# A change to a kernel

A Trainium2 kernel in Tile. Each change is traced through the code before it is run; then its result is given, and at the end why.

## The inputs

From the reference program:

~~~python
D_MODEL = 1024
BATCH = 1
SEQ = 1024
DEPTH = 1
DEC_BATCH = 8
DEC_SEQ = 1
PAST_LEN = 1024
PAGE_SIZE = 128
RW_HEADS = 8
RW_HEAD_DIM = 64
RW_WIDTH = RW_HEADS * RW_HEAD_DIM
DECAY_LORA = 64
AAA_LORA = 64
GATE_LORA = 128
RW_COLS = 3 * RW_WIDTH + DECAY_LORA + AAA_LORA + GATE_LORA
RW_SPLITS = (RW_WIDTH, 2 * RW_WIDTH, 3 * RW_WIDTH, 3 * RW_WIDTH + DECAY_LORA,
             3 * RW_WIDTH + DECAY_LORA + AAA_LORA)
GN_EPS = 64e-5
SWA_HEADS = 8
SWA_KV_HEADS = 2
SWA_GROUPS = SWA_HEADS // SWA_KV_HEADS
SWA_HEAD_DIM = 64
SWA_Q = SWA_HEADS * SWA_HEAD_DIM
SWA_KV = SWA_KV_HEADS * SWA_HEAD_DIM
WINDOW = 128
BLOCK = 128
ROPE_THETA = 500000.0
ROPE_DIM = SWA_HEAD_DIM // 4
MEM_LEN = 256
MEM_HEADS = 4
MEM_HEAD_DIM = 128
MEM_WIDTH = MEM_HEADS * MEM_HEAD_DIM
N_BRANCH = 3
D_FF = 4 * D_MODEL
NORM_EPS = 1e-5
IN_COLS = RW_COLS + SWA_Q + 2 * SWA_KV + MEM_WIDTH + N_BRANCH * D_MODEL
kernel_name = 'hybrid_rwkv7_swa_sink_memxattn_decode_step'
F32 = jnp.float32
~~~

The reference program's inputs, by name, type and shape:

~~~text
x_prompt: float32 [1, 1024, 1024]
x_sample: float32 [8, 1, 1024]
state_rwkv: float32 [1, 8, 8, 64, 64]
state_rwkv_shift: float32 [1, 8, 1792]
cache_swa_k: float32 [1, 8, 128, 2, 64]
cache_swa_v: float32 [1, 8, 128, 2, 64]
cache_mem_k: float32 [1, 8, 256, 4, 128]
cache_mem_v: float32 [1, 8, 256, 4, 128]
mem_prompt: float32 [1, 256, 1024]
norm_mix: float32 [1, 1024]
w_in: float32 [1, 1024, 6144]
rw_mu: float32 [1, 1792]
rw_w0: float32 [1, 512]
rw_w2: float32 [1, 64, 512]
rw_a0: float32 [1, 512]
rw_a2: float32 [1, 64, 512]
rw_g2: float32 [1, 128, 512]
rw_k_k: float32 [1, 512]
rw_k_a: float32 [1, 512]
rw_r_k: float32 [1, 8, 64]
rw_ln_w: float32 [1, 512]
rw_ln_b: float32 [1, 512]
q_norm: float32 [1, 64]
k_norm: float32 [1, 64]
swa_sinks: float32 [1, 8]
mem_norm: float32 [1, 1024]
w_mem_kv: float32 [1, 1024, 1024]
xq_norm: float32 [1, 128]
xk_norm: float32 [1, 128]
w_br_a: float32 [1, 512, 1024]
w_br_b: float32 [1, 512, 1024]
w_br_c: float32 [1, 512, 1024]
w_out: float32 [1, 1024, 1024]
norm_ffn: float32 [1, 1024]
w_up: float32 [1, 1024, 4096]
w_down: float32 [1, 4096, 1024]
~~~

## The kernel

This version passes the check below. Parts that the changes do not touch are left out, as marked.

~~~python
from contextlib import ExitStack
import numpy as np
import concourse.bass as bass
import concourse.tile as tile
from concourse import mybir
from concourse._compat import with_exitstack
F32 = mybir.dt.float32
F32R = mybir.dt.float32r
I32 = mybir.dt.int32
AF = mybir.ActivationFunctionType
ALU = mybir.AluOpType
AX = mybir.AxisListType
PSUM = bass.MemoryType.PSUM
DRAM = bass.MemoryType.DRAM
P = 128
T = 1024
NS = 8
NT = T + NS
D = 1024
KT = D // P
GR = [(0, 384), (384, 384), (768, 264)]
TT = [(i * P, P) for i in range(8)] + [(T, NS)]
# ... lines 23 to 25 left out
CH = 64
NC_ = T // CH
NEG = -1.0e30
HALF_E = 0.3032653298563167
# ... lines 30 to 33 left out
C_MU, C_W0, C_A0, C_KK, C_KA, C_RK, C_LW, C_LB, C_FN, C_QN, C_KN, C_XN, C_N = (
    0, 14, 18, 22, 26, 30, 34, 38, 42, 50, 51, 52, 53)
def consts():
    ident = np.eye(P, dtype=np.float32)
# ... lines 38 to 41 left out
    gmask = np.concatenate([half, half], axis=0)
# ... lines 43 to 47 left out
    hsel = np.zeros((P, 2), np.float32)
    hsel[:64, 0] = 1.0
    hsel[64:, 1] = 1.0
    bd = np.zeros((P, P), np.float32)
# ... lines 52 to 56 left out
    cs, sn = np.cos(ang).astype(np.float32), np.sin(ang).astype(np.float32)
# ... lines 58 to 64 left out
    xinit = np.zeros((P, 8, 32), np.float32)
# ... lines 66 to 78 left out
def tile_step(ctx, tc, I, O):
    nc = tc.nc
    V, A, G, PE, SY = nc.vector, nc.scalar, nc.gpsimd, nc.tensor, nc.sync
    cnt = [0]
    def mark(n):
        if MARK is not None:
            MARK.append((n, nc.get_next_instruction_name()))
    def mk(pool, tag, shape, dt=F32, bufs=1):
        cnt[0] += 1
        return pool.tile(list(shape), dt, name=f"{tag}_{cnt[0]}", tag=tag, bufs=bufs)
    cp = ctx.enter_context(tc.tile_pool(name="cp", bufs=1, reuse_waits="tile"))
    ring = ctx.enter_context(tc.tile_pool(name="ring", bufs=1, reuse_waits="tile"))
# ... lines 91 to 93 left out
    dr = ctx.enter_context(tc.tile_pool(name="dr", bufs=1, space=DRAM))
    def mm_bank(shape=(P, 512)):
        return mk(pm, "mm", shape, bufs=3)
    def sm_bank(shape=(P, 512)):
        return mk(pm, "sm", shape, bufs=3)
    def cp_bank(shape=(P, 512)):
        return mk(pm, "cp", shape, bufs=2)
# ... lines 101 to 105 left out
    def rsqrt(v, y, t):
        V.tensor_scalar(y.bitcast(I32), v.bitcast(I32), 1, None, op0=ALU.logical_shift_right)
        V.tensor_scalar(y.bitcast(I32), y.bitcast(I32), -1.0, MAGIC, op0=ALU.mult, op1=ALU.add)
        for _ in range(3):
            V.tensor_tensor(t, y, y, ALU.mult)
            V.scalar_tensor_tensor(t, t, -0.5, v, ALU.mult, ALU.mult)
            V.scalar_tensor_tensor(y, t, 1.5, y, ALU.add, ALU.mult)
# ... lines 113 to 117 left out
    ident = const("c_ident", [P, P])
# ... lines 119 to 137 left out
    def wpiece(src, a, n, pool=None, tag="w", hbufs=2, eng=V):
        st = mk(ring, "wst", [P, a, n], F32, 2)
# ... lines 140 to 148 left out
    def dense(out, ws, xs, first=True, last=True):
        n = len(ws)
        for k in range(n):
# ... lines 152 to 154 left out
            end = PE.matmul(out, lhsT=wl, rhs=xh, start=False, stop=last and k == n - 1)
# ... lines 156 to 161 left out
    sp = start.enter_context(tc.tile_pool(name="start", bufs=1, reuse_waits="tile"))
    def norm_tile(pool, xt, rows, gain, on_act, put, bufs=3):
# ... lines 164 to 186 left out
    for i, (c0, n) in enumerate(TT):
        xt = mk(sp, "xin", [P, D], F32, 9)
# ... lines 189 to 194 left out
    for i, (c0, n) in enumerate(TT):
# ... lines 196 to 205 left out
    def col(c):
        return pv[:, c:c + 1]
    hsel = const("c_hsel", [P, 2])
    evs = [None, None]
    def slices(c0, evac):
        if not hold and evs[0] is not None:
            hold.append((evs[0],))
        w = wpiece(w_in[:, :, c0:c0 + P], KT, P, eng=G)
        for g, (s, n) in enumerate(GR):
            b = mm_bank([P, n])
            for ks in (range(0, 3), range(3, 6), range(6, KT)):
                dense(b, [(w[0][:, k], w[1][:, k]) for k in ks], [(h[g][0][:, k], h[g][1][:, k]) for k in ks],
                      first=ks[0] == 0, last=ks[-1] == KT - 1)
                if ks[-1] == KT - 1:
                    op = evac(g, s, n, b)
                yield
        evs[:] = evs[1], op
    def flush(gen):
        for _ in gen:
# ... lines 225 to 238 stand in the diff
        for q in range(2):
            b = (sm_bank, cp_bank)[q]([P, 4, P])
            for k in range(4):
                PE.transpose(b[:, k, :n], xt[:n, (4 * q + k) * P:(4 * q + k + 1) * P], ident[:n, :n])
            A.activation(xr[:, 4 * q:4 * q + 4, :n], b[:, :, :n], AF.Copy)
        G.dma_start(xT_d[:, :, c0:c0 + n].rearrange("k p n -> p k n"), xr[:, :, :n])
    start.close()
    gate_d = mk(dr, "gate", [24, P, NT])
    mark('gatedef')
    todo = list(range(24))
    def gate():
        mark('gates')
        i = todo.pop(0)
        def evac(g, s, w, b):
            gt = mk(hp, "gt", [P, w], F32, 2)
            op = A.activation(gt, b, AF.Tanh, scale=0.5)
            G.dma_start(gate_d[i, :, s:s + w], gt)
            return op
        for _ in slices(G0 + i * P, evac):
            yield
            mark('gates')
    def gates(n):
        for _ in range(min(n, len(todo))):
            flush(gate())
    mark('rwinit')
    oa_d = mk(dr, "oa", [4, P, NT])
    zs_d = mk(dr, "zs", [12, P, NT])
    a_d = mk(dr, "amat", [8, 16, 2, 32, 32])
    x_d = mk(dr, "xmat", [8, 16, 2, 32, 32])
    svec_d = mk(dr, "svec", [6, NS, 512])
    ys_d = mk(dr, "ysmp", [NS, 512])
    rw, rwa = ExitStack(), ExitStack()
    ra = rwa.enter_context(tc.tile_pool(name="rwkva", bufs=1, reuse_waits="tile"))
    rk = rw.enter_context(tc.tile_pool(name="rwkvk", bufs=1, side="right", reuse_waits="tile"))
# ... lines 273 to 279 left out
    gmask = mk(rk, "gmask", [P, P])
    SY.dma_start(gmask, I["c_gmask"])
    bd = mk(rk, "bd", [P, P])
    SY.dma_start(bd, I["c_bd"])
    xinit = mk(ra, "xinit", [P, 8, 32])
    SY.dma_start(xinit, I["c_xinit"])
    wa = mk(ra, "wa", [P, 512])
    SY.dma_start(wa[0:64], I["rw_w2"][0])
    SY.dma_start(wa[64:128], I["rw_a2"][0])
    g2 = mk(rk, "g2", [P, 512])
    SY.dma_start(g2, I["rw_g2"][0])
    hw0 = mk(rk, "hw0", [P, 12])
    V.tensor_scalar(hw0[:, 0:8], pv[:, C_W0:C_W0 + 8], 0.5, None, op0=ALU.mult)
    V.tensor_scalar(hw0[:, 8:12], pv[:, C_KA:C_KA + 4], -1.0, 1.0, op0=ALU.mult, op1=ALU.add)
    one64 = mk(rk, "one64", [P, CH])
    V.memset(one64, 1.0)
    bvs = mk(cp, "bvs", [P, 4, NS])
    gs = mk(cp, "gs", [P, 4, NS])
    states = [[mk(rk, f"st{j}{i}", [P, P]) for i in range(2)] for j in range(4)]
    for j in range(4):
        for i in range(2):
            G.memset(states[j][i], 0.0)
    def rw_proj(mt, out):
        z = mk(ra, "z", [P, NT + 1])
# ... lines 304 to 306 left out
        yield from slices(mt * P, evac)
        G.tensor_copy(zl[:, :, mt], z[:, T:T + 9])
        V.tensor_tensor(out[:, 0:T], z[:, 0:T], z[:, 1:T + 1], ALU.subtract)
        V.tensor_tensor(out[:, T:NT], shT[:, :, mt], z[:, T + 1:NT + 1], ALU.subtract)
        V.scalar_tensor_tensor(out, out, col(C_MU + mt), z[:, 1:NT + 1], ALU.mult, ALU.add)
    mark('lora proj')
    wd = mk(ra, "wd", [P, NT])
    flush(rw_proj(12, wd))
    A.activation(wd[0:64], wd[0:64], AF.Tanh)
    sg = mk(rk, "sg", [P, NT])
    flush(rw_proj(13, sg))
    A.activation(sg, sg, AF.Tanh, scale=0.5)
    V.tensor_scalar(sg, sg, 0.5, 0.5, op0=ALU.mult, op1=ALU.add)
# ... lines 320 to 326 stand in the diff
            SY.dma_start(zs_d[mt], zs)
    flush(pair_proj(0))
    mark('mem')
    mem_ = ExitStack()
    sp = mem_.enter_context(tc.tile_pool(name="mem", bufs=1, side="right", reuse_waits="tile"))
    def put_mem(t):
        def put(b, q):
            o = (slice(None), slice(4 * q, 4 * q + 4), slice(t * P, t * P + P))
            A.activation(hm[0][o], b, AF.Copy)
            V.tensor_tensor(hm[1][o], b, hm[0][o].bitcast(F32), ALU.subtract)
        return put
    gmem = mk(sp, "gmem", [P, D])
    SY.dma_start(gmem, I["mem_norm"][0].partition_broadcast(P))
    hm = (mk(sp, "hmh", [P, KT, 256], F32R), mk(sp, "hml", [P, KT, 256], F32R))
    for t in range(2):
        xt = mk(sp, "xin", [P, D], F32, 2)
        SY.dma_start(xt, I["mem_prompt"][0, t * P:(t + 1) * P, :])
        norm_tile(sp, xt, P, gmem, t == 0, put_mem(t), 2)
# ... lines 345 to 349 left out
    for hf in range(2):
        bb = [mm_bank(), mm_bank()]
        for kp in range(4):
            w = wpiece(wkv[:, 2 * kp:2 * kp + 2, hf * 512:hf * 512 + 512], 2, 512)
            for mt in range(2):
                ms = slice(mt * P, mt * P + P)
                dense(bb[mt], [(hm[0][:, 2 * kp + k, ms], hm[1][:, 2 * kp + k, ms]) for k in range(2)],
                      [(w[0][:, k], w[1][:, k]) for k in range(2)], first=kp == 0, last=kp == 3)
        for mt in range(2):
            if hf == 0:
                sq = mk(sp, "msq", [P, 4, P])
                A.activation(sq, bb[mt].rearrange("p (a b) -> p a b", a=4), AF.Square)
                ss = mk(sp, "mss", [P, 3, 4])
                V.tensor_reduce(ss[:, 0], sq, AX.X, ALU.add)
                V.tensor_scalar(ss[:, 0], ss[:, 0], 1.0 / P, 1e-5, op0=ALU.mult, op1=ALU.add)
                rsqrt(ss[:, 0], ss[:, 1], ss[:, 2])
                mkn = mk(sp, "mkn", [P, 4, P], F32, 2)
                V.tensor_tensor(mkn, bb[mt].rearrange("p (a b) -> p a b", a=4),
                                ss[:, 1].unsqueeze(2).to_broadcast([P, 4, P]), ALU.mult)
                V.tensor_tensor(mkn, mkn, xkg.unsqueeze(1).to_broadcast([P, 4, P]), ALU.mult)
                G.dma_start(O[6][0, 0, mt * P:(mt + 1) * P], mkn)
                G.dma_start(mk_d[mt], mkn)
            else:
                mvt = mk(sp, "mvt", [P, 512], F32, 2)
                A.activation(mvt, bb[mt], AF.Copy)
# ... lines 375 to 608 stand in the diff
    xs_d = mk(dr, "xsd", [NS, 512])
    ms_ = ExitStack()
    xa = ms_.enter_context(tc.tile_pool(name="xatta", bufs=1, reuse_waits="tile"))
    xs, xsqs = mk(xa, "xs", [P, NS, 4]), mk(xa, "xsqs", [P, NS, 4])
    def xhead(hd):
        mark(f'X{hd}')
        xg = mk(xa, "xg", [P, NT])
        xsq = mk(xa, "xsq", [P, NT])
        xh, xl = mk(xa, "xh", [P, NT], F32R, 4), mk(xa, "xl", [P, NT], F32R, 4)
        def evac(g, s, n, b):
            A.activation(xsq[:, s:s + n], b, AF.Square)
            return A.activation(xg[:, s:s + n], b, AF.Copy, scale=col(C_XN))
        in_proj(X0 + hd * P, evac)
        A.activation(xh, xg, AF.Copy)
        V.tensor_tensor(xl, xg, xh.bitcast(F32), ALU.subtract)
        G.tensor_copy(xs[:, :, hd], xg[:, T:NT])
        G.tensor_copy(xsqs[:, :, hd], xsq[:, T:NT])
        sb = sm_bank([P, 8])
        for i in range(8):
            PE.matmul(sb[:, i:i + 1], lhsT=xsq[:, i * P:(i + 1) * P], rhs=ones, start=True, stop=True)
        sn = mk(xa, "xsn", [P, 4, 8], F32, 4)
        V.tensor_scalar(sn[:, 0], sb, 1.0 / P, 1e-5, op0=ALU.mult, op1=ALU.add)
        rsqrt(sn[:, 0], sn[:, 1], sn[:, 2])
        V.tensor_scalar(sn[:, 1], sn[:, 1], P ** -0.5, None, op0=ALU.mult)
# ... lines 633 to 643 stand in the diff
    zlt = mk(rp, "zlt", [9 * NRT, P])
    V.tensor_copy(zlt, b)
    G.dma_start(O[3].rearrange("a b (t p) -> (a b t) p", p=P), zlt[0:NRT])
    G.dma_start(O[9].rearrange("a b (t p) -> (a b t) p", p=P), zlt[NRT:])
    rw.close()
    smp_ = ExitStack()
    xm = smp_.enter_context(tc.tile_pool(name="xsmp", bufs=1, side="right", reuse_waits="tile"))
    xp = ms_.enter_context(tc.tile_pool(name="xattb", bufs=1, side="right", reuse_waits="tile"))
    def xunit(hd, u, xh, xl, sn):
        mark(f'XA{hd}')
        b = cp_bank([P, 2, 256])
        for a in range(2):
            ts = slice((2 * u + a) * P, (2 * u + a + 1) * P)
            pins[0] = dense(b[:, a], [(xh[:, ts], xl[:, ts])], [(mkT[0][:, hd], mkT[1][:, hd])])
        mx = mk(xp, "mx", [P, 4, 2], F32, 6)
        pins[1] = V.tensor_reduce(mx[:, 0], b, AX.X, ALU.max)
        V.tensor_tensor(mx[:, 1], mx[:, 0], sn[:, 3, 2 * u:2 * u + 2], ALU.mult)
        e = mk(xp, "e", [P, 2, 256], F32, 5)
        for a in range(2):
            A.activation(e[:, a], b[:, a], AF.Exp, bias=mx[:, 1, a:a + 1], scale=sn[:, 1, 2 * u + a:2 * u + a + 1],
# ... lines 664 to 670 left out
        for mt in range(2):
# ... lines 672 to 685 left out
    def skewed(units, lag=(0, 1, 2)):
# ... lines 687 to 700 left out
    for mt in range(2):
# ... lines 702 to 713 left out
    def rwkv_sample():
# ... lines 715 to 751 left out
        Y = mk(xm, "kc", [NS, 512], F32, 5)
        SY.dma_start(Y, ys_d)
        st = mk(xm, "gst", [NS, 8, 6])
        ag = mk(xm, "gag", [NS, 8, 2])
# ... lines 756 to 758 left out
        vv = mk(xm, "gvv", [NS, 3, 8])
        V.tensor_scalar(vv[:, 0], ag[:, :, 1], 64e-5, None, op0=ALU.add)
        rsqrt(vv[:, 0], vv[:, 1], vv[:, 2])
        for i in range(8):
            ys = Y[:, i * 64:i * 64 + 64]
# ... lines 764 to 781 left out
    def xsample():
# ... lines 783 to 788 left out
        sb = sm_bank([32, 1])
        PE.matmul(sb, lhsT=xsqs.rearrange("p b h -> p (b h)"), rhs=ones, start=True, stop=True)
        sv = mk(xm, "xssv", [32, 8])
# ... lines 792 to 814 left out
        for mt in range(2):
# ... lines 816 to 820 left out
        A.activation(es, b, AF.Exp, bias=sv[:, 4:5], scale=sv[:, 1:2], accum_out=sv[:, 5:6])
# ... lines 822 to 826 left out
        for mt in range(2):
# ... lines 828 to 846 left out
    def both():
        r, x = rwkv_sample(), xsample()
        for _ in r:
# ... lines 850 to 853 left out
        for _ in x:
# ... lines 855 to 867 left out
    bp = sw.enter_context(tc.tile_pool(name="swab", bufs=1, side="right", reuse_waits="tile"))
# ... lines 869 to 883 left out
        for hh in (0, 64):
# ... lines 885 to 889 left out
    def head_norm(sq, ntile, post):
        sb = sm_bank([P, 9, 2])
        for i, (c0, n) in enumerate(TT[:ntile]):
            PE.matmul(sb[:n, i], lhsT=sq[:, c0:c0 + n], rhs=hsel, start=True, stop=True)
        sn = mk(bp, "sn", [P, 3, 9, 2], F32, 2)
# ... lines 895 to 906 left out
    sn = head_norm(ksq, 9, 1.0)
    for q in range(3):
        tl = TT[4 * q:4 * q + 4]
        c0, n = tl[0][0], sum(w for _, w in tl)
# ... lines 911 to 952 left out
    for i, nm in enumerate(("cache_swa_k", "cache_swa_v")):
# ... lines 954 to 957 left out
    def qtile(j):
# ... lines 959 to 965 left out
        sn = head_norm(qsq, 8, 0.125)
# ... lines 967 to 1025 left out
    def qunits():
        tiles = [qtile(0)]
        for j in range(4):
            if j < 3:
                tiles.append(qtile(j + 1))
            else:
                flush(smp)
                swe.close()
                ep.append(early.enter_context(tc.tile_pool(name="branch", bufs=1, reuse_waits="tile")))
# ... lines 1035 to 1098 left out
        A.activation(s, s, AF.Exp, bias=rw_[:, 5:6], accum_out=rw_[:, 6:7])
# ... lines 1100 to 1139 left out
    def split_out(pool, d, x=""):
        oh, ol = [mk(pool, f"o{c}{x}", [P, 4, NT], F32R) for c in "hl"]
        for j in range(4):
            mark('split')
            st = mk(ring, "wst", [P, NT], F32, 2)
# ... lines 1145 to 1163 left out
    for i, (d, nm, gi) in enumerate(((oc_d, "w_br_c", 16), (oa_d, "w_br_a", 0), (ob_d, "w_br_b", 8))):
# ... lines 1165 to 1190 left out
    def sbuf(name, side=None):
        st = ctx.enter_context(ExitStack())
        return st, st.enter_context(tc.tile_pool(name=name, bufs=1, side=side, reuse_waits="tile"))
    pz = ctx.enter_context(tc.tile_pool(name="pz", bufs=1, space=PSUM))
    cb = [sbuf("cb0")[1], None]
    pp = sbuf("pp")[1]
# ... lines 1197 to 1200 left out
    def parts(t):
# ... lines 1202 to 1246 left out
    def second_norm(p):
# ... lines 1248 to 1252 left out
        sn = mk(wo1, "sn", [N3, 3, 6], F32, 2)
# ... lines 1254 to 1287 left out
    for _ in out_pass(0):
# ... lines 1289 to 1294 left out
    for _ in norm:
# ... lines 1296 to 1310 left out
    def stream(units, load, block, keys, done, slots, lead=None, after=None):
# ... lines 1312 to 1341 left out
        def fill():
            while at[0] < len(seq) and seq[at[0]][0] in raw and free:
                u, i = seq[at[0]]
                at[0] += 1
                if i == 5:
                    add(u, 5, (1, 0), (1, 1), ALU.add)
                    add(u, 6, ws[u, 5], (0, 0), ALU.subtract)
                    add(u, 3, (0, 1), ws[u, 6], ALU.subtract)
                elif i == 7:
                    add(u, 7, (0, 0), (1, 0), ALU.subtract)
                x = {1: (0, 0), 2: (0, 1), 4: (1, 1)}.get(i)
                x = ws[u, i] if x is None else x
                sl = free.pop(0)
                t = mk(sl[0], sl[1], [P, 2, len(keys(u)), P], F32R, sl[2])
                for (hi, v), (lo, _) in zip(segs(t[:, 0], u, x), segs(t[:, 1], u, x)):
                    A.activation(hi, v, AF.Copy)
                    low(lo, v, hi)
                left[u, i] = t, sl
                if i == 4 and u + 2 < units:
                    raw[u + 2] = load(u + 2)
# ... lines 1362 to 1398 left out
    wsx, tf = [], []
# ... lines 1400 to 1496 left out
    def after(u, i):
        if u < 2 and i == 3:
            load_x1(2)
        c, j = u // 4, u % 4
        if c + 1 < len(SZ):
            ahead = [r for r in pairs[c + 1] if r - 4 < pairs[c][0]]
            late = [r for r in pairs[c + 1] if r not in ahead]
            if j < len(ahead) and i == 1:
                fq.append(feeding(ahead[j]))
            while fq and next(fq[0], None) is None:
                fq.pop(0)
            if j == 2 and i == 1:
                for r in late:
                    feed(r)
            if j == 3:
                for r in late:
                    f = feeds[r]
                    feed_put(r)(i, f[i])
                    if i == 2:
                        G.tensor_tensor(f[4], f[2], f[6], ALU.subtract)
        if c == len(SZ) - 1 and i in (3, 4):
            m = 2 * j + (i == 4)
            z = bank(2)
            zz = z.rearrange("p l (t n) -> p (l t) n", n=P)
            for t in range(8):
                PE.transpose(zz[:, t], x1[m][:, t * P:(t + 1) * P], ident)
            yt = mk(ring, "wst", [P, 8, P], F32, 2)
            A.activation(yt, zz, AF.Copy)
            SY.dma_start(O[0][0, :, m * P:(m + 1) * P].rearrange("(t p) d -> p t d", p=P), yt)
            if m % 4 == 3:
                z = bank(2)
                for q in range(4):
                    PE.transpose(z[:NS, 0, q * P:(q + 1) * P], x1[m - 3 + q][:, T:NT], ident)
                yt = ubt((NS, 512))
                A.activation(yt, z[:NS, 0], AF.Copy)
                SY.dma_start(O[1].rearrange("b s d -> (b s) d")[:, (m - 3) * P:(m + 1) * P], yt)
# ... lines 1533 to 1535 left out
        for _ in feeding(r):
# ... lines 1537 to 1546 left out
def kernel(**inputs):
# ... lines 1548 to 1550 left out
    arrays, ins, outs = {}, {}, []
# ... lines 1552 to 1554 left out
        ins[name] = nc.dram_tensor(f"in_{name}", a.shape, mybir.dt.from_np(a.dtype), kind="ExternalInput").ap()
    for i, shape in enumerate(_OUTS):
        outs.append(nc.dram_tensor(f"out_{i}", shape, F32, kind="ExternalOutput").ap())
# ... lines 1558 to 1561 left out
~~~

## The check

Each version is built for the chip and then run in the instruction-level simulator with its race detector on. The run must end, and the outputs must be finite and agree with the reference within bounds. A version can fail by a data race, a semaphore race, a deadlock, NaN or inf, wrong values, a read of memory that it has not written, or a refusal by the build. The simulator fills memory that was never written with NaN and refuses most reads of bytes that still belong to an earlier tile. Tile gives a tile its slot at its first write; tiles of one tag take their slots in the order in which the code first writes them, while other ready work may be reordered; a deadlock over slots is found when the kernel is built.

## Change 1, to the kernel above

~~~diff
--- before.py
+++ after.py
@@ -225,14 +225,6 @@
             pass
     def in_proj(c0, evac):
         flush(slices(c0, evac))
-    filler = []
-    def fill(op, n=1):
-        with tc.issue_after(op.ins):
-            while n and filler:
-                if next(filler[0], filler) is filler:
-                    filler.pop(0)
-                else:
-                    n -= 1
     mark('xT')
     for (c0, n), xt in zip(TT, xts):
         xr = mk(sp, "xr", [P, KT, P], F32, 9)
@@ -320,7 +312,7 @@
     def pair_proj(j):
         mark(f'P{j}')
         for mt in (4 + j, j, 8 + j):
-            zs = mk(ra, "zso", [P, NT], F32, 2)
+            zs = mk(ra, "zso", [P, NT])
             for _ in rw_proj(mt, zs):
                 yield
                 mark(f'P{j}')
@@ -375,234 +367,325 @@
                 G.dma_start(O[7][0, 0, mt * P:(mt + 1) * P].rearrange("m a d -> m (a d)"), mvt)
                 G.dma_start(mv_d[mt], mvt)
     mem_.close()
+    flush(pair_proj(1))
     rp = rw.enter_context(tc.tile_pool(name="rwkvb", bufs=1, side="right", reuse_waits="tile"))
-    HN = NC_ // 2
-    W = T // 2
-    def unit(j, hf):
-        u = 2 * j + hf
-        t0 = W * hf
-        n = W + NS * hf
-        js = slice(j * P, (j + 1) * P)
-        parts = [(0, 256), (256, 264)] if hf else [(0, 512)]
-        mark(f'F{j}{hf}')
-        zr, zk, zv = [mk(ra, nm, [P, W + NS], F32, 2) for nm in ("zr", "zk", "zv")]
-        for t, mt in ((zk, 4 + j), (zr, j), (zv, 8 + j)):
-            SY.dma_start(t[:, :n], zs_d[mt, :, t0:t0 + n])
-        lw, aa = mk(ra, "lw", [P, W + NS]), mk(ra, "aa", [P, W + NS])
-        for s, w in parts:
-            ts = slice(t0 + s, t0 + s + w)
-            b = sm_bank([P, w])
-            PE.matmul(b, lhsT=wa[0:64, js], rhs=wd[0:64, ts], start=True, stop=True)
-            A.activation(lw[:, s:s + w], b, AF.Tanh, bias=hw0[:, j:j + 1], scale=0.5)
-            b = sm_bank([P, w])
-            PE.matmul(b, lhsT=wa[64:128, js], rhs=wd[64:128, ts], start=True, stop=True)
-            A.activation(aa[:, s:s + w], b, AF.Tanh, bias=hw0[:, 4 + j:5 + j], scale=0.5)
-        V.tensor_scalar(lw[:, :n], lw[:, :n], -HALF_E, -HALF_E, op0=ALU.mult, op1=ALU.add)
-        V.tensor_scalar(aa[:, :n], aa[:, :n], 0.5, 0.5, op0=ALU.mult, op1=ALU.add)
-        if hf:
-            sv = mk(ra, "sv", [P, 6, NS])
-            A.activation(sv[:, 1], lw[:, W:n], AF.Exp)
-        for c in range(HN):
-            cs = slice(c * CH, c * CH + CH)
-            V.tensor_tensor_scan(lw[:, cs], one64, lw[:, cs], 0.0, ALU.mult, ALU.add)
-        kk, tmp = mk(ra, "kk", [P, W + NS]), mk(ra, "tmp", [P, HN, CH + 1])
-        tf = tmp.rearrange("p c t -> p (c t)")
-        A.activation(tf[:, :n], zk[:, :n], AF.Square, scale=col(C_KK + j))
-        tl = [(i * P, P) for i in range(4)] + ([(W, NS)] if hf else [])
-        nt = len(tl)
-        sb = sm_bank([P, 5, 2])
-        for i, (c0, w) in enumerate(tl):
-            PE.matmul(sb[:w, i], lhsT=tf[:, c0:c0 + w], rhs=hsel, start=True, stop=True)
-        sn = mk(ra, "sn", [P, 3, 5, 2])
-        V.tensor_scalar(sn[:, 0, 0:4], sb[:, 0:4], 1e-24, None, op0=ALU.max)
-        if hf:
-            G.memset(sn[:, 0, 4], 1.0)
-            V.tensor_scalar(sn[0:NS, 0, 4], sb[0:NS, 4], 1e-24, None, op0=ALU.max)
-        rsqrt(sn[:, 0, :nt], sn[:, 1, :nt], sn[:, 2, :nt])
-        for q in range(0, nt, 4):
-            tq = tl[q:q + 4]
-            c0, w4 = tq[0][0], sum(w for _, w in tq)
-            b = sm_bank([P, 512])
-            for i, (s, w) in enumerate(tq):
+    W, Q4, HN = T // 2, T // 4, NC_ // 2
+    WS = W + 2 * NS
+    def unit(jj, q):
+        u = 4 * jj + q
+        t0 = Q4 * q
+        end = q == 3
+        n = WS if end else W
+        tag = f'{jj}{q}'
+        pr = slice(2 * jj, 2 * jj + 2)
+        js = [slice((2 * jj + e) * P, (2 * jj + e + 1) * P) for e in range(2)]
+        spans = [[slice(e * Q4, e * Q4 + Q4)] + ([slice(W + e * NS, W + e * NS + NS)] if end else []) for e in range(2)]
+        banks = [(0, W, [(e, slice(e * Q4, e * Q4 + Q4), slice(t0, t0 + Q4)) for e in range(2)])]
+        if end:
+            banks.append((W, 2 * NS, [(e, slice(e * NS, e * NS + NS), slice(T, NT)) for e in range(2)]))
+        zr = zk = zv = lw = aa = sv = kk = tmp = tl = nt = bv = gc = BR = CK = GM = gm = CKT = UV = X = Y = None
+        def forms():
+            nonlocal zr, zk, zv, lw, aa, sv, kk, tmp, tl, nt, bv, gc, BR, CK
+            mark('F' + tag)
+            zr, zk, zv = [mk(ra, nm, [P, WS], F32, 2) for nm in ("zr", "zk", "zv")]
+            for t, mt in ((zk, 4), (zr, 0), (zv, 8)):
+                z = zs_d[mt + 2 * jj:mt + 2 * jj + 2].rearrange("j p n -> p j n")
+                SY.dma_start(t[:, 0:W].rearrange("p (j n) -> p j n", j=2), z[:, :, t0:t0 + Q4])
+                if end:
+                    SY.dma_start(t[:, W:n].rearrange("p (j n) -> p j n", j=2), z[:, :, T:NT])
+            lw, aa = mk(ra, "lw", [P, WS]), mk(ra, "aa", [P, WS])
+            for s, w, cols in banks:
+                for t, hs, h0 in ((lw, slice(0, 64), 0), (aa, slice(64, 128), 4)):
+                    b = sm_bank([P, w])
+                    for e, c, ts in cols:
+                        PE.matmul(b[:, c], lhsT=wa[hs, js[e]], rhs=wd[hs, ts], start=True, stop=True)
+                    for e, c, ts in cols:
+                        i = h0 + 2 * jj + e
+                        A.activation(t[:, s + c.start:s + c.stop], b[:, c], AF.Tanh, bias=hw0[:, i:i + 1], scale=0.5)
+            yield
+            mark('F' + tag)
+            V.tensor_scalar(lw[:, :n], lw[:, :n], -HALF_E, -HALF_E, op0=ALU.mult, op1=ALU.add)
+            V.tensor_scalar(aa[:, :n], aa[:, :n], 0.5, 0.5, op0=ALU.mult, op1=ALU.add)
+            if end:
+                sv = mk(ra, "sv", [P, 2, 6, NS])
+                A.activation(sv[:, :, 1], lw[:, W:n].rearrange("p (j n) -> p j n", j=2), AF.Exp)
+            yield
+            mark('F' + tag)
+            for c in range(HN):
+                cs = slice(c * CH, c * CH + CH)
+                V.tensor_tensor_scan(lw[:, cs], one64, lw[:, cs], 0.0, ALU.mult, ALU.add)
+            kk, tmp = mk(ra, "kk", [P, WS]), mk(ra, "tmp", [P, WS])
+            for e in range(2):
+                for c in spans[e]:
+                    A.activation(tmp[:, c], zk[:, c], AF.Square, scale=col(C_KK + 2 * jj + e))
+            yield
+            mark('F' + tag)
+            tl = [(i * P, P) for i in range(4)] + ([(W, 2 * NS)] if end else [])
+            nt = len(tl)
+            sb = sm_bank([P, 5, 2])
+            for i, (c0, w) in enumerate(tl):
+                PE.matmul(sb[:w, i], lhsT=tmp[:, c0:c0 + w], rhs=hsel, start=True, stop=True)
+            yield
+            mark('F' + tag)
+            sn = mk(ra, "sn", [P, 3, 5, 2])
+            V.tensor_scalar(sn[:, 0, 0:4], sb[:, 0:4], 1e-24, None, op0=ALU.max)
+            if end:
+                G.memset(sn[:, 0, 4], 1.0)
+                V.tensor_scalar(sn[0:2 * NS, 0, 4], sb[0:2 * NS, 4], 1e-24, None, op0=ALU.max)
+            rsqrt(sn[:, 0, :nt], sn[:, 1, :nt], sn[:, 2, :nt])
+            yield
+            mark('F' + tag)
+            bb = []
+            for s, w, cols in banks:
+                b = sm_bank([P, w])
+                for i, (c0, cw) in enumerate(tl):
+                    if s <= c0 < s + w:
+                        for hh in range(2):
+                            PE.matmul(b[hh * 64:hh * 64 + 64, c0 - s:c0 - s + cw],
+                                      lhsT=sn[:cw, 1, i, hh:hh + 1].to_broadcast([cw, 64]), rhs=ident[:cw, :cw],
+                                      start=True, stop=True)
+                bb.append(b)
+            yield
+            mark('F' + tag)
+            for (s, w, cols), b in zip(banks, bb):
+                for e, c, ts in cols:
+                    o = slice(s + c.start, s + c.stop)
+                    V.scalar_tensor_tensor(kk[:, o], zk[:, o], col(C_KK + 2 * jj + e), b[:, c], ALU.mult, ALU.mult)
+            yield
+            mark('F' + tag)
+            for e in range(2):
+                i = 2 * jj + e
+                for c in spans[e]:
+                    V.tensor_scalar(tmp[:, c], aa[:, c], col(C_KA + i), hw0[:, 8 + i:9 + i], op0=ALU.mult, op1=ALU.add)
+            V.tensor_tensor(zk[:, :n], zk[:, :n], tmp[:, :n], ALU.mult)
+            for e in range(2):
+                for c in spans[e]:
+                    V.scalar_tensor_tensor(tmp[:, c], zr[:, c], col(C_RK + 2 * jj + e), zk[:, c], ALU.mult, ALU.mult)
+            yield
+            mark('F' + tag)
+            bv = mk(rp, "bv", [P, WS], F32, 3)
+            for s, w, cols in banks:
+                b = sm_bank([P, w])
+                PE.matmul(b, lhsT=bd, rhs=tmp[:, s:s + w], start=True, stop=True)
+                V.tensor_tensor(bv[:, s:s + w], b, zv[:, s:s + w], ALU.mult)
+            V.tensor_tensor(aa[:, :n], aa[:, :n], kk[:, :n], ALU.mult)
+            if end:
+                G.tensor_copy(bvs[:, pr], bv[:, W:n].rearrange("p (j n) -> p j n", j=2))
+                for i, t in ((0, zr), (2, zk), (3, zv), (4, kk), (5, aa)):
+                    G.tensor_copy(sv[:, :, i], t[:, W:n].rearrange("p (j n) -> p j n", j=2))
+                b = sm_bank([12 * NS, P])
+                PE.transpose(b, sv.rearrange("p e a b -> p (e a b)"), ident)
+                svt = mk(ra, "svt", [12 * NS, P])
+                A.activation(svt, b, AF.Copy)
+                for e in range(2):
+                    SY.dma_start(svec_d.rearrange("a b n -> (a b) n")[:, js[e]], svt[e * 6 * NS:(e + 1) * 6 * NS])
+            def ch(t):
+                return t[:, 0:W].rearrange("p (c t) -> p c t", t=CH)
+            gc = mk(rp, "gc", [P, HN], F32, 2)
+            ex = tmp[:, 0:HN * (CH + 1)].rearrange("p (c t) -> p c t", c=HN)
+            G.memset(ex[:, :, 0:1], 1.0)
+            A.activation(ex[:, :, 1:CH + 1], ch(lw), AF.Exp)
+            A.activation(lw[:, 0:W], lw[:, 0:W], AF.Exp, scale=-1.0)
+            G.tensor_copy(gc, ex[:, :, CH])
+            yield
+            mark('F' + tag)
+            BR, CK = mk(rp, "BR", [P, HN, 2, CH], F32, 2), mk(ra, "CK", [P, HN, 2, CH])
+            V.scalar_tensor_tensor(BR[:, :, 0], ch(kk), -1.0, ex[:, :, 0:CH], ALU.mult, ALU.mult)
+            V.tensor_tensor(CK[:, :, 0], ch(aa), ch(lw), ALU.mult)
+            V.tensor_tensor(BR[:, :, 1], ch(zr), ex[:, :, 1:CH + 1], ALU.mult)
+            V.tensor_tensor(CK[:, :, 1], ch(zk), ch(lw), ALU.mult)
+        def within():
+            nonlocal GM, gm, CKT, UV, X
+            mark('G' + tag)
+            GM = mk(rp, "GM", [P, HN, 2, P], F32, 2)
+            for c4 in range(2):
+                if c4:
+                    yield
+                    mark('G' + tag)
+                bb = [sm_bank([P, 4, P]), sm_bank([P, 4, P])]
+                for i in range(4):
+                    for hh in range(2):
+                        hs = slice(hh * 64, hh * 64 + 64)
+                        PE.matmul(bb[hh][:, i], lhsT=CK[hs, 4 * c4 + i].rearrange("p a t -> p (a t)"),
+                                  rhs=BR[hs, 4 * c4 + i].rearrange("p a t -> p (a t)"), start=True, stop=True)
                 for hh in range(2):
-                    PE.matmul(b[hh * 64:hh * 64 + 64, s - c0:s - c0 + w],
-                              lhsT=sn[:w, 1, q + i, hh:hh + 1].to_broadcast([w, 64]), rhs=ident[:w, :w],
-                              start=True, stop=True)
-            V.scalar_tensor_tensor(kk[:, c0:c0 + w4], zk[:, c0:c0 + w4], col(C_KK + j), b[:, :w4], ALU.mult, ALU.mult)
-        V.tensor_scalar(tf[:, :n], aa[:, :n], col(C_KA + j), hw0[:, 8 + j:9 + j], op0=ALU.mult, op1=ALU.add)
-        V.tensor_tensor(zk[:, :n], zk[:, :n], tf[:, :n], ALU.mult)
-        V.tensor_tensor(tf[:, :n], zr[:, :n], zk[:, :n], ALU.mult)
-        bdr = mk(ra, "bdr", [P, P])
-        V.tensor_scalar(bdr, bd, col(C_RK + j), None, op0=ALU.mult)
-        bv = mk(rp, "bv", [P, W + NS], F32, 2)
-        for s, w in parts:
-            b = sm_bank([P, w])
-            PE.matmul(b, lhsT=bdr, rhs=tf[:, s:s + w], start=True, stop=True)
-            V.tensor_tensor(bv[:, s:s + w], b, zv[:, s:s + w], ALU.mult)
-        V.tensor_tensor(aa[:, :n], aa[:, :n], kk[:, :n], ALU.mult)
-        if hf:
-            G.tensor_copy(bvs[:, j], bv[:, W:n])
-            for i, t in ((0, zr), (2, zk), (3, zv), (4, kk), (5, aa)):
-                G.tensor_copy(sv[:, i], t[:, W:n])
-            b = sm_bank([6 * NS, P])
-            PE.transpose(b, sv.rearrange("p a b -> p (a b)"), ident)
-            svt = mk(ra, "svt", [6 * NS, P])
-            A.activation(svt, b, AF.Copy)
-            SY.dma_start(svec_d.rearrange("a b n -> (a b) n")[:, js], svt)
-        def ch(t):
-            return t[:, 0:W].rearrange("p (c t) -> p c t", t=CH)
-        gc = mk(rp, "gc", [P, HN], F32, 2)
-        G.memset(tmp[:, :, 0:1], 1.0)
-        A.activation(tmp[:, :, 1:CH + 1], ch(lw), AF.Exp)
-        A.activation(lw[:, 0:W], lw[:, 0:W], AF.Exp, scale=-1.0)
-        G.tensor_copy(gc, tmp[:, :, CH])
-        BR, CK = mk(rp, "BR", [P, HN, 2, CH], F32, 2), mk(ra, "CK", [P, HN, 2, CH])
-        V.scalar_tensor_tensor(BR[:, :, 0], ch(kk), -1.0, tmp[:, :, 0:CH], ALU.mult, ALU.mult)
-        V.tensor_tensor(CK[:, :, 0], ch(aa), ch(lw), ALU.mult)
-        V.tensor_tensor(BR[:, :, 1], ch(zr), tmp[:, :, 1:CH + 1], ALU.mult)
-        V.tensor_tensor(CK[:, :, 1], ch(zk), ch(lw), ALU.mult)
-        mark(f'G{j}{hf}')
-        GM = mk(rp, "GM", [P, HN, 2, P], F32, 2)
-        for c4 in range(2):
-            bb = [sm_bank([P, 4, P]), sm_bank([P, 4, P])]
+                    V.tensor_tensor(GM[:, 4 * c4:4 * c4 + 4, hh], bb[hh], gmask.unsqueeze(1).to_broadcast([P, 4, P]), ALU.mult)
+            gm = GM.rearrange("p c h t -> p (c h) t")
+            for k in range(2):
+                ks = slice(32 * k, 32 * k + 32)
+                SY.dma_start(a_d[u, :, k].rearrange("m s t -> s m t"), gm[ks, :, ks])
+            yield
+            mark('G' + tag)
+            for x in range(2):
+                xs_ = slice(4 * x, 4 * x + 4)
+                G.tensor_tensor(CK[:, xs_].rearrange("p c a t -> p c (a t)"), CK[:, xs_].rearrange("p c a t -> p c (a t)"),
+                                gc[:, xs_].unsqueeze(2).to_broadcast([P, 4, P]), ALU.mult)
+            CKT, UV = mk(rp, "CKT", [P, HN, P], F32, 2), mk(rp, "UV", [P, HN, P], F32, 2)
+            for x in range(2):
+                b = sm_bank([P, 4, P])
+                for i in range(4):
+                    PE.transpose(b[:, i], CK[:, 4 * x + i].rearrange("p a t -> p (a t)"), ident)
+                A.activation(CKT[:, 4 * x:4 * x + 4], b, AF.Copy)
+            b = sm_bank([P, 4, P])
             for i in range(4):
+                PE.transpose(b[:, i], zv[:, i * P:(i + 1) * P], ident)
+            for par in range(2):
+                A.activation(UV[64:128].rearrange("p (c e) v -> p c e v", e=2)[:, :, par], b[par * 64:par * 64 + 64], AF.Copy)
+            yield
+            mark('I' + tag)
+            AT = mk(ra, "AT", [P, 32, 32])
+            for x in range(4):
+                SY.dma_start(AT[32 * x:32 * x + 32], a_d[u].rearrange("m k s t -> (m k) s t"))
+            X = mk(rp, "X", [P, 8, 32])
+            V.tensor_copy(X, xinit)
+            for s in range(31):
+                if s in (7, 14, 21):
+                    yield
+                    mark('I' + tag)
+                r, w = s // 4 + 1, 31 - s
+                xt = mk(ra, "xt", [P, 80])
+                o = xt[:, :r * w].rearrange("p (a b) -> p a b", b=w)
+                V.tensor_tensor(o, X[:, 0:r, s:s + 1].to_broadcast([P, r, w]), AT[:, s:s + 1, s + 1:].to_broadcast([P, r, w]),
+                                ALU.mult)
+                V.tensor_tensor(X[:, 0:r, s + 1:], X[:, 0:r, s + 1:], o, ALU.add)
+            xv = x_d[u].rearrange("m k (c q) t -> q (m k) c t", q=4)
+            for x in range(4):
+                SY.dma_start(xv[x], X[32 * x:32 * x + 32])
+            for k in range(2):
+                ks = slice(32 * k, 32 * k + 32)
+                SY.dma_start(gm[ks, :, ks], x_d[u, :, k].rearrange("m c t -> c m t"))
+            yield
+            mark('Io' + tag)
+            XW = mk(rp, "XW", [64, 16, 32])
+            V.transpose(XW[0:32], gm[0:32, :, 0:32])
+            b = sm_bank([64, 16, 32])
+            for m in range(16):
+                PE.matmul(b[32:64, m], lhsT=gm[0:32, m, 32:64], rhs=XW[0:32, m], start=True, stop=True)
+            A.activation(XW[32:64], b[32:64], AF.Copy)
+            yield
+            mark('Io' + tag)
+            b = sm_bank([32, 16, 32])
+            for m in range(16):
+                PE.matmul(b[:, m], lhsT=XW[32:64, m], rhs=gm[32:64, m, 32:64], start=True, stop=True)
+            A.activation(gm[0:32, :, 32:64], b, AF.Copy)
+        def chain():
+            nonlocal Y
+            mark('C' + tag)
+            Y = mk(rp, "Y", [P, 4, P], F32, 2)
+            UVc = UV.rearrange("p (e c) v -> p e c v", e=2)
+            Yc = Y.rearrange("p (e i) v -> p e i v", e=2)
+            both = [(e, hh, slice(hh * 64, hh * 64 + 64)) for e in range(2) for hh in range(2)]
+            for cc in range(4):
+                ST = [states[2 * jj + e] for e in range(2)]
+                S, S2 = [t[cc % 2] for t in ST], [t[(cc + 1) % 2] for t in ST]
+                cs = [cc, 4 + cc]
+                pp = cp_bank([P, 2, P])
+                for e, hh, hs in both:
+                    PE.matmul(pp[:, e, hs], lhsT=GM[64:128, cs[e], hh], rhs=UV[64:128, cs[e], hs], start=e + hh == 0,
+                              stop=True, skip_group_check=e + hh > 0)
+                for e in range(2):
+                    PE.matmul(pp[:, e], lhsT=BR[:, cs[e]].rearrange("p a t -> p (a t)"), rhs=S[e], start=False, stop=True,
+                              skip_group_check=True)
+                pt = mk(rp, "pt", [64, 2, P], F32, 2)
+                A.activation(pt, pp[0:64], AF.Copy)
+                yield
+                mark('C' + tag)
+                pz = cp_bank([P, 512])
+                pu, ps = pz[0:64, 0:2 * P].rearrange("p (e v) -> p e v", e=2), pz[:, 2 * P:3 * P].rearrange("p (e v) -> p e v", e=2)
+                for e, hh, hs in both:
+                    PE.matmul(pu[:, e, hs], lhsT=GM[0:64, cs[e], hh, 0:64], rhs=pt[:, e, hs], start=True, stop=True)
+                A.activation(UVc[0:64, :, cc], pu, AF.Copy)
+                yield
+                mark('C' + tag)
+                for e, hh, hs in both:
+                    PE.matmul(ps[hs, e], lhsT=CKT[:, cs[e], hs], rhs=UV[:, cs[e], hs], start=True, stop=True)
+                for e, hh, hs in both:
+                    PE.matmul(pp[64:128, e, hs], lhsT=GM[0:64, cs[e], hh, 64:128], rhs=UV[0:64, cs[e], hs], start=False, stop=True,
+                              skip_group_check=True)
+                A.activation(Yc[(cc % 2) * 64:(cc % 2) * 64 + 64, :, cc // 2], pp[64:128], AF.Copy)
+                yield
+                mark('C' + tag)
+                for e, hh, hs in both:
+                    V.scalar_tensor_tensor(S2[e][hs, hs], S[e][hs, hs], gc[hs, cs[e]:cs[e] + 1], ps[hs, e], ALU.mult, ALU.add)
+                if cc < 3:
+                    yield
+                    mark('C' + tag)
+        def after():
+            mark('N' + tag)
+            if end:
+                b = sm_bank([P, 2, P])
+                for e in range(2):
+                    PE.transpose(b[:, e], states[2 * jj + e][0], ident)
+                so = mk(rp, "so", [P, 2, 64])
                 for hh in range(2):
                     hs = slice(hh * 64, hh * 64 + 64)
-                    PE.matmul(bb[hh][:, i], lhsT=CK[hs, 4 * c4 + i].rearrange("p a t -> p (a t)"),
-                              rhs=BR[hs, 4 * c4 + i].rearrange("p a t -> p (a t)"), start=True, stop=True)
-            for hh in range(2):
-                V.tensor_tensor(GM[:, 4 * c4:4 * c4 + 4, hh], bb[hh], gmask.unsqueeze(1).to_broadcast([P, 4, P]), ALU.mult)
-        gm = GM.rearrange("p c h t -> p (c h) t")
-        for k in range(2):
-            ks = slice(32 * k, 32 * k + 32)
-            SY.dma_start(a_d[u, :, k].rearrange("m s t -> s m t"), gm[ks, :, ks])
-        CKT, UV = mk(rp, "CKT", [P, HN, P], F32, 2), mk(rp, "UV", [P, HN, P], F32, 2)
-        for q in range(2):
+                    A.activation(so[hs], b[hs, :, hs], AF.Copy)
+                for e in range(2):
+                    i = 4 * jj + 2 * e
+                    SY.dma_start(O[2][0, 0, i:i + 2].rearrange("h v k -> (h v) k"), so[:, e])
+            st = mk(rp, "gst", [P, 8, 6])
+            ag = mk(rp, "gag", [P, 8, 2])
+            for i in range(8):
+                V.bn_stats(st[:, i], Y[:, i // 2, (i % 2) * 64:(i % 2) * 64 + 64])
+                V.bn_aggr(ag[:, i], st[:, i])
+            yield
+            mark('N' + tag)
+            vv = mk(rp, "gvv", [P, 3, 8])
+            V.tensor_scalar(vv[:, 0], ag[:, :, 1], 64e-5, None, op0=ALU.add)
+            rsqrt(vv[:, 0], vv[:, 1], vv[:, 2])
+            for i in range(8):
+                ys = Y[:, i // 2, (i % 2) * 64:(i % 2) * 64 + 64]
+                V.tensor_scalar(ys, ys, ag[:, i, 0:1], vv[:, 1, i:i + 1], op0=ALU.subtract, op1=ALU.mult)
+            yield
+            mark('N' + tag)
             b = sm_bank([P, 4, P])
             for i in range(4):
-                PE.transpose(b[:, i], CK[:, 4 * q + i].rearrange("p a t -> p (a t)"), ident)
-            A.activation(CKT[:, 4 * q:4 * q + 4], b, AF.Copy)
-        b = sm_bank([P, 4, P])
-        for i in range(4):
-            PE.transpose(b[:, i], zv[:, i * P:(i + 1) * P], ident)
-        for par in range(2):
-            A.activation(UV[64:128].rearrange("p (c e) v -> p c e v", e=2)[:, :, par], b[par * 64:par * 64 + 64], AF.Copy)
-        mark(f'I{j}{hf}')
-        AT = mk(ra, "AT", [P, 32, 32])
-        for q in range(4):
-            SY.dma_start(AT[32 * q:32 * q + 32], a_d[u].rearrange("m k s t -> (m k) s t"))
-        X = mk(rp, "X", [P, 8, 32])
-        V.tensor_copy(X, xinit)
-        for s in range(31):
-            r, w = s // 4 + 1, 31 - s
-            xt = mk(ra, "xt", [P, 80])
-            o = xt[:, :r * w].rearrange("p (a b) -> p a b", b=w)
-            V.tensor_tensor(o, X[:, 0:r, s:s + 1].to_broadcast([P, r, w]), AT[:, s:s + 1, s + 1:].to_broadcast([P, r, w]),
-                            ALU.mult)
-            V.tensor_tensor(X[:, 0:r, s + 1:], X[:, 0:r, s + 1:], o, ALU.add)
-        yield
-        mark(f'Io{j}{hf}')
-        xv = x_d[u].rearrange("m k (c q) t -> q (m k) c t", q=4)
-        for q in range(4):
-            SY.dma_start(xv[q], X[32 * q:32 * q + 32])
-        for k in range(2):
-            ks = slice(32 * k, 32 * k + 32)
-            SY.dma_start(gm[ks, :, ks], x_d[u, :, k].rearrange("m c t -> c m t"))
-        XW = mk(rp, "XW", [64, 16, 32])
-        V.transpose(XW[0:32], gm[0:32, :, 0:32])
-        b = cp_bank([64, 16, 32])
-        for m in range(16):
-            PE.matmul(b[32:64, m], lhsT=gm[0:32, m, 32:64], rhs=XW[0:32, m], start=True, stop=True)
-        A.activation(XW[32:64], b[32:64], AF.Copy)
-        b = cp_bank([32, 16, 32])
-        for m in range(16):
-            PE.matmul(b[:, m], lhsT=XW[32:64, m], rhs=gm[32:64, m, 32:64], start=True, stop=True)
-        A.activation(gm[0:32, :, 32:64], b, AF.Copy)
-        mark(f'C{j}{hf}')
-        Y = mk(rp, "Y", [P, 4, P])
-        for c in range(HN):
-            S, S2 = states[j][c % 2], states[j][(c + 1) % 2]
-            pp = cp_bank([P, P])
-            PE.matmul(pp, lhsT=BR[:, c].rearrange("p a t -> p (a t)"), rhs=S, start=True, stop=False)
-            for hh in range(2):
-                hs = slice(hh * 64, hh * 64 + 64)
-                pp1 = PE.matmul(pp[0:64, hs], lhsT=GM[64:128, c, hh, 0:64], rhs=UV[64:128, c, hs], start=False, stop=hh == 1)
-            sgm = mk(rp, "sgm", [P, P], F32, 2)
-            G.tensor_scalar(sgm, S, gc[:, c:c + 1], None, op0=ALU.mult)
-            yield pp1
-            mark(f'C{j}{hf}')
-            pt = mk(rp, "pt", [64, P], F32, 2)
-            A.activation(pt, pp[0:64], AF.Copy)
-            pz = cp_bank([P, 2, P])
-            pu, ps = pz[0:64, 0], pz[:, 1]
-            for hh in range(2):
-                hs = slice(hh * 64, hh * 64 + 64)
-                pu1 = PE.matmul(pu[:, hs], lhsT=GM[0:64, c, hh, 0:64], rhs=pt[:, hs], start=True, stop=True)
-            yield pu1
-            mark(f'C{j}{hf}')
-            A.activation(UV[0:64, c], pu, AF.Copy)
-            PE.matmul(ps, lhsT=CKT[:, c], rhs=UV[:, c], start=True, stop=True)
-            for hh in range(2):
-                hs = slice(hh * 64, hh * 64 + 64)
-                V.scalar_tensor_tensor(S2[hs, hs], ps[hs, hs], gc[hs, c:c + 1], sgm[hs, hs], ALU.mult, ALU.add)
-            for hh in range(2):
-                hs = slice(hh * 64, hh * 64 + 64)
-                py1 = PE.matmul(pp[64:128, hs], lhsT=GM[:, c, hh, 64:128], rhs=UV[:, c, hs], start=False, stop=hh == 1)
-            yield py1
-            mark(f'C{j}{hf}')
-            A.activation(Y[(c % 2) * 64:(c % 2) * 64 + 64, c // 2], pp[64:128], AF.Copy)
-        mark(f'N{j}{hf}')
-        if hf:
-            b = cp_bank([P, P])
-            PE.transpose(b, states[j][0], ident)
-            so = mk(rp, "so", [P, 64])
-            for hh in range(2):
-                hs = slice(hh * 64, hh * 64 + 64)
-                A.activation(so[hs], b[hs, hs], AF.Copy)
-            SY.dma_start(O[2][0, 0, 2 * j:2 * j + 2].rearrange("h v k -> (h v) k"), so)
-        st = mk(rp, "gst", [P, 8, 6])
-        ag = mk(rp, "gag", [P, 8, 2])
-        for i in range(8):
-            V.bn_stats(st[:, i], Y[:, i // 2, (i % 2) * 64:(i % 2) * 64 + 64])
-            V.bn_aggr(ag[:, i], st[:, i])
-        vv = mk(rp, "gvv", [P, 3, 8])
-        V.tensor_scalar(vv[:, 0], ag[:, :, 1], 64e-5, None, op0=ALU.add)
-        rsqrt(vv[:, 0], vv[:, 1], vv[:, 2])
-        for i in range(8):
-            ys = Y[:, i // 2, (i % 2) * 64:(i % 2) * 64 + 64]
-            V.tensor_scalar(ys, ys, ag[:, i, 0:1], vv[:, 1, i:i + 1], op0=ALU.subtract, op1=ALU.mult)
-        b = cp_bank([P, 4, P])
-        for i in range(4):
-            PE.transpose(b[:, i], Y[:, i], ident)
-        V.scalar_tensor_tensor(bv[:, 0:W], b.rearrange("p a t -> p (a t)"), col(C_LW + j), bv[:, 0:W], ALU.mult, ALU.add)
-        for s, w in parts:
-            b = cp_bank([P, w])
-            PE.matmul(b, lhsT=g2[:, js], rhs=sg[:, t0 + s:t0 + s + w], start=True, stop=True)
-            m = min(w, W - s)
-            V.scalar_tensor_tensor(bv[:, s:s + m], bv[:, s:s + m], col(C_LB + j), b[:, :m], ALU.add, ALU.mult)
-            if m < w:
-                V.tensor_copy(gs[:, j], b[:, m:w])
-        SY.dma_start(oa_d[j, :, t0:t0 + W], bv[:, 0:W])
-    def run(chain):
-        for op in chain:
-            if op is not None:
-                fill(op, NS_)
-    NG, NS_ = 3, 1
-    prev = None
-    for hf in range(2):
-        for j in range(4):
-            g = unit(j, hf)
-            next(g)
-            if hf == 0 and j < 3:
-                filler.append(pair_proj(j + 1))
-            else:
-                filler.extend(gate() for _ in range(NG))
-            if prev is not None:
-                run(prev)
-            for f in filler:
-                flush(f)
-            filler.clear()
-            prev = g
+                PE.transpose(b[:, i], Y[:, i], ident)
+            b = b.rearrange("p a t -> p (a t)")
+            for e in range(2):
+                c = spans[e][0]
+                V.scalar_tensor_tensor(bv[:, c], b[:, c], col(C_LW + 2 * jj + e), bv[:, c], ALU.mult, ALU.add)
+            yield
+            mark('N' + tag)
+            for s, w, cols in banks:
+                b = sm_bank([P, w])
+                for e, c, ts in cols:
+                    PE.matmul(b[:, c], lhsT=g2[:, js[e]], rhs=sg[:, ts], start=True, stop=True)
+                if s == 0:
+                    for e, c, ts in cols:
+                        V.scalar_tensor_tensor(bv[:, c], bv[:, c], col(C_LB + 2 * jj + e), b[:, c], ALU.add, ALU.mult)
+                else:
+                    V.tensor_copy(gs[:, pr], b.rearrange("p (j n) -> p j n", j=2))
+            SY.dma_start(oa_d[pr, :, t0:t0 + Q4].rearrange("j p n -> p j n"), bv[:, 0:W].rearrange("p (j n) -> p j n", j=2))
+        return forms(), within(), chain(), after()
+    ENG = {mybir.EngineType.PE, mybir.EngineType.DVE}
+    FILL = (2, 1, 1, 1, 1, 1, 1, 1, 1, 1)
+    units = [unit(jj, q) for jj in range(2) for q in range(4)]
+    def step(u, k, n=1):
+        if 0 <= u < 8:
+            for _ in range(n):
+                next(units[u][k], None)
+    SLOTS = ["gF", "Gf", "G*f", "Gf", "N", "*G", "Gf", "Gf", "*Gf", "Nf", "Nf", "*NGf"]
+    def beat(u, fill):
+        for i, slot in enumerate(SLOTS):
+            step(u, 2)
+            for x in slot:
+                if x == "*":
+                    step(u, 2)
+                else:
+                    step(*{"g": (u, 1), "F": (u + 1, 0), "G": (u + 1, 1), "f": (u + 2, 0), "N": (u - 1, 3)}[x])
+            for _ in range(fill):
+                next(work, None)
+    def jobs():
+        for j in (2, 3):
+            yield from pair_proj(j)
+        while todo:
+            yield from gate()
+    work = jobs()
+    with tc.manual_schedule(engines=ENG):
+        for u in range(-2, 8):
+            beat(u, FILL[u + 2])
+    prev = units[7][3]
     rwa.close()
     mark('xatt')
     oc_d = mk(dr, "oc", [4, P, NT])
@@ -633,11 +716,9 @@
         V.tensor_scalar(sn[:, 3], sn[:, 1], -1.0, None, op0=ALU.mult)
         return xh, xl, sn
     heads = [xhead(hd) for hd in range(4)]
-    filler.extend(gate() for _ in range(2))
-    run(prev)
-    for f in filler:
-        flush(f)
-    filler.clear()
+    mark('gates')
+    gates(2)
+    flush(prev)
     mark('zl')
     b = sm_bank([9 * NRT, P])
     PE.transpose(b, zl.rearrange("p a b -> p (a b)"), ident)
~~~

### Trace

1. The diff, hunk by hunk.
 - Hunk 1 removes `filler` and `fill`, the helper that issued filler work behind an instruction.
 - Hunk 2 cuts tag `zso` in `ra` from 2 slots to 1.
 - Hunk 3 runs `flush(pair_proj(1))` early. It re-cuts each unit from one pair × half sequence to two pairs × a quarter, and splits each unit into the generators `forms`, `within`, `chain`, `after`. It changes tags in `ra`/`rp` (`bv` 3, `Y` 2, `pt` [64,2,P], no `sgm`, no `bdr`), uses `sm` (3 banks) and `cp` (2 banks), and drives everything with `beat`, `FILL` and the generator `work` under `manual_schedule` for PE and DVE.
 - Hunk 4 replaces the filler tail by `gates(2)` and `flush(prev)`.

2. Segment counts.
 - `forms` has 9 yields, so 10 segments. Per beat, `f` occurs in slots 1, 2, 3, 6, 7, 8, 9, 10, 11, which is 9 times. The tenth is `F` in slot 0 of the next beat.
 - `within` yields once in the c4 loop, after `a_d`, after `UV`, at s = 7, 14, 21, after the `gm` DMAs and after the first `XW` product: 8 yields, 9 segments. `G` occurs 8 times, and `g` next beat is the ninth.
 - `chain` has 4+4+4+4 = 16 segments. There are 12 slot heads plus 4 stars.
 - `after` has 4 segments, and `N` occurs 4 times.
 All counts match, so every unit is fully traced; unit 7's `after` is flushed in hunk 4.

3. Can the held `sm` banks deadlock? `sb` is written in forms segment 4 (slot 6) and read in segment 5 (slot 7). Between them come chain (`cp`), filler (`mm`) and `within` segment 6, which is pure vector work. `bb` holds up to 2 banks from segment 6 (slot 8) to segment 7 (slot 9). Between them come chain, filler and `N` segment 2, none taking `sm`. In the other segments each bank's readers stand in the same segment. With 3 slots no cycle forms.

4. `cp`: `pp` is last read by the `Yc` copy in segment 3, and `pz` by the DVE `S2` update in segment 4. The next `pp` is written in the following segment 1 and the next `pz` in segment 2, so each release precedes its reuse.

5. SBUF slots.
 - `lw`, `aa`, `tmp`, `kk` (1 slot): unit u+1 ends its use in `F`, slot 0, before unit u+2's first `f` in slot 1.
 - `CK`: last read is `G` in slot 3; its next write is in the next beat.
 - `GM`, `CKT`, `UV`, `BR`: units u and u+1 live, 2 slots.
 - `gc`: unit u+2's write is in slot 11 after chain segment 16 of unit u, because "*NGf" puts `f` last.
 - `bv`: `N` segment 4 of unit u-1 precedes the same `f`, so 3 slots suffice.

6. Does `pp` accumulate correctly? The first matmul (e=hh=0) has start=True and covers all 128 partitions, clearing the bank's bits in all quadrants. The other three overwrite their disjoint columns, and the `BR` matmuls add. The Trainium skill's PSUM page gives this as a working idiom: `first_mm` only on the first matmul issued in the bank, other groups on disjoint columns. Later `pp[64:128, e, hs]` adds the `UV[0:64]` part. In `pz`, start=True clears bits, not data, and no group there accumulates. The sum equals the old `GM[:, c, hh, 64:128]` product split in two.

7. Shapes and indices. `WS` = 528; `ex` uses 8×65 = 520 columns. `sv` gives 2·6·8 = 96 rows and `svt` is split at 48. Chunks 0–3 are e=0 and 4–7 are e=1, matching `cs = [cc, 4 + cc]`. Four chunks per unit leave the state at index 0, which the next quarter and `after` read. `S2` mixes one SBUF and one PSUM input. These hold.

8. Space: `rp` grows by 2176 (`bv`) + 2048 (`Y`) + 1024 (`pt`) − 1024 (`sgm`) + 256 (`so`) = 4480 bytes. `ra` changes by 192+96+32+192−512−4128 = −4128. Net growth is about 352 bytes before padding; svt changes partitions only. The full total cannot be formed.

9. Is `zs_d` complete before unit 4 reads it? Each `slices` call yields 3 groups × 3 K-ranges = 9 times. `pair_proj` covers 3 column tiles, so 27 yields, and pairs 2 and 3 give 54. Unit 4's first `f` comes in beat 2, slot 1. Before beat 2, filler calls number 24 + 12·3 = 60. The 55th call finishes pair 3, so its DMAs precede the reads. Closed by the count.

10. Where does `work` end? `beat` calls `next(work, None)` `fill` times per slot, with 12 slots. `FILL` has one 2 and nine 1s: 24 + 108 = 132 calls. After 54 yields for the pairs, 78 go to gates. At 9 yields per gate that is 8 whole gates (72) and 6 yields into a ninth. The printed lines 304–306 of `rw_proj` are left out, but `yield from slices(mt * P, evac)` is printed and supplies the 9.

11. State of that ninth gate: `i = todo.pop(0)` has taken index 8 off `todo`. Its sixth yield is the last K-range of group g=1, so `evac` ran for (0,384) and (384,384). Group (768,264) has neither its matmuls nor `G.dma_start(gate_d[i, :, s:s + w], gt)`.

12. Does anything resume it? After the `with` block come `prev = units[7][3]` and `rwa.close()`; hunk 4 calls `gates(2)`, which does `flush(gate())` and pops indices 9 and 10 afresh. `work` is a name introduced by this diff, used only in `beat`, and lines outside the hunks are unchanged. Any later `gates(n)` takes from `todo`, where 8 no longer stands. The old code ran `flush(f)` over every filler; its removal took the drain with it. So `gate_d[8, :, 768:1032]` has no writer.

13. Who reads it? The branch loop lists `(ob_d, "w_br_b", 8)`, giving that branch gates from index 8 on. The reading lines are left out, yet all 24 gates over NT columns enter the output, and the table names 8 as a start. The read takes 264 columns of DRAM never written, which the simulator holds as NaN. Whether the later left-out calls also cover the rest of `todo` (13 gates remain, against 7 before) is not visible and is not needed.

14. Weighing: slots, banks and arithmetic of the re-cut units hold. The certain fault, on every schedule, is the abandoned ninth gate: its last column group stays unwritten and is read in the branch stage. The build has no visible reason to refuse. The forecast is a read of never-written memory, with NaN as its visible form.

Verdict before the run: it reads memory that it has not written, or goes out of bounds (chance of passing: 5 in 100).

### Result

The version produced NaN or inf.

~~~text
NonfiniteError: gate_96_539 has 33792 nan elements, 25.581395348837212%
~~~

## Trying a fix

Steps 10 to 13 found this fault. `gate_96_539` has 33792 NaN elements: 128 partitions × 264 columns, the group (768, 264) of index 8, out of 128 × 1032, which is 25.58%. A repair must finish the ninth gate without popping a tenth, leaving `todo` at 15.

~~~diff
--- before.py
+++ after.py
@@ -680,5 +680,5 @@
         for j in (2, 3):
             yield from pair_proj(j)
-        while todo:
+        while len(todo) > 15:
             yield from gate()
     work = jobs()
@@ -686,4 +686,5 @@
         for u in range(-2, 8):
             beat(u, FILL[u + 2])
+    flush(work)
     prev = units[7][3]
     rwa.close()
~~~

Nine gates need 54 + 81 = 135 yields against 132 calls, so `work` never runs dry inside the beats, and `flush(work)` issues the last three K-ranges, their copy and their DMA. `todo` stays at 15, so later calls meet the same list as in the failing run. The pools used stay open and no tag grows. The remaining risk is a fault that the NaN hid, such as later calls sized for 7 gates where 13 remain. Chance of passing: 82 in 100.

The patched version passed the check.

The run confirms that finishing the ninth gate suffices and that no other fault was hidden in the simulator; no chip ran it. The patch cures: the missing matmuls, copy and DMA are issued, outside `manual_schedule`. The literal 15 is what the 132 calls of `FILL` leave in `todo`; it sets how many gates are done here, and with another `FILL` the call `flush(work)` would still finish every gate that was started. "without popping a tenth" is no must: `flush(work)` alone would also write the columns, by draining all of `todo`.

## Why change 1 failed

The rule comes from the check: memory that was never written holds NaN. A generator's remaining writes are issued only if it is resumed, and `todo.pop(0)` takes the index at a gate's start, so no later `gates(n)` can supply what an abandoned gate owes.

Before the change, `flush(f)` over every entry of `filler` finished each started gate.

A chip would be harmed too: by the code, those 264 columns have no writer, so stale DRAM contents would gate that branch (not run).

The trace in hindsight. The forecast was right. Steps 10 to 12 decided it: 132 calls, 54 for the pairs, 78 = 8·9 + 6, and no later resumption of `work`; these steps hold. The message's count equals exactly one missing group, which supports the read that step 13 could only infer from the branch table. Index 8 in step 11 assumes that no left-out line pops `todo` earlier; the message does not print the index. Step 13 left open whether later calls cover the 13 remaining gates; the patched version leaves the same 13 and passes, so the left-out lines likely do. It also keeps the re-cut units of steps 2 to 8, so those closures have the support of its simulator pass; nothing there settles a chip.

To carry over. When a change replaces drained generators by one generator advanced a fixed number of times, divide the calls by the yields per job, and check that a job left unfinished, whose index is already popped, is resumed before its output is read.
